# A change to a kernel

A Trainium2 kernel in raw Bass for eight cores. Each change is traced through the code before it is run; then its result is given, and at the end why.

## The inputs

From the reference program:

~~~python
D_MODEL = 1024
BATCH = 1
SEQ = 1024
DEPTH = 1
MIX_WIDTH = D_MODEL
ATTN_WIDTH = MIX_WIDTH // 2
POOL_WIDTH = MIX_WIDTH - ATTN_WIDTH
N_DIFF_HEADS = 4
DIFF_HEAD_DIM = ATTN_WIDTH // N_DIFF_HEADS // 2
DIFF_V_DIM = 2 * DIFF_HEAD_DIM
POOL_WINDOWS = (2, 4, 8, 16)
N_POOL_GROUPS = len(POOL_WINDOWS)
POOL_GROUP_DIM = POOL_WIDTH // N_POOL_GROUPS
IN_WIDTH = 3 * ATTN_WIDTH + POOL_WIDTH
FF_MULTIPLE = 256
D_FF = ((8 * D_MODEL + 3 * FF_MULTIPLE - 1) // (3 * FF_MULTIPLE)) * FF_MULTIPLE
Q_BLOCK = 128
NORM_EPS = 1e-5
kernel_name = "hymba_diffattn_multiscale_pool_block"
_drawn_inputs = setup_inputs
def setup_inputs(seed: int = 0) -> dict:
    key = jax.random.key(seed)
    ks = jax.random.split(key, 14)
    f32 = jnp.float32
    def nrm(k, shape, fan_in):
        return jax.random.normal(k, shape, f32) * (fan_in ** -0.5)
    def gain(k, shape):
        return 1.0 + 0.02 * jax.random.normal(k, shape, f32)
    return {
        "x": jax.random.normal(ks[0], (BATCH, SEQ, D_MODEL), f32),
        "norm1_g": gain(ks[1], (DEPTH, D_MODEL)),
        "w_in": nrm(ks[2], (DEPTH, D_MODEL, IN_WIDTH), D_MODEL),
        "lam_qk": 0.1 * jax.random.normal(ks[3], (DEPTH, 4, DIFF_HEAD_DIM), f32),
        "subln_g": gain(ks[4], (DEPTH, DIFF_V_DIM)),
        "pool_w": nrm(ks[5], (DEPTH, N_POOL_GROUPS, POOL_GROUP_DIM, POOL_GROUP_DIM), POOL_GROUP_DIM),
        "pool_scale": gain(ks[6], (DEPTH, POOL_WIDTH)),
        "w_out": nrm(ks[7], (DEPTH, MIX_WIDTH, D_MODEL), MIX_WIDTH),
        "norm2_g": gain(ks[8], (DEPTH, D_MODEL)),
        "w_gate": nrm(ks[9], (DEPTH, D_MODEL, D_FF), D_MODEL),
        "w_up": nrm(ks[10], (DEPTH, D_MODEL, D_FF), D_MODEL),
        "w_down": nrm(ks[11], (DEPTH, D_FF, D_MODEL), D_FF),
        "final_g": gain(ks[12], (D_MODEL,)),
    }
def setup_inputs(seed=0):
    import zlib
    import numpy as np
    out = dict(_drawn_inputs(seed))
    spreads = {}
    factors = {'lam_qk': 8.0, 'subln_g': 5.884, 'pool_scale': 5.288, 'norm2_g': 5.004, 'final_g': 2.894}
    for name, (base, spread) in spreads.items():
        noise = np.random.default_rng([zlib.crc32(name.encode()), seed]).standard_normal(out[name].shape)
        drawn = base * np.exp(spread * noise) if base else spread * noise
        out[name] = __import__('jax').numpy.asarray(drawn.astype(out[name].dtype))
    for name, factor in factors.items():
        out[name] = (out[name] * factor).astype(out[name].dtype)
    return out
~~~

## The kernel

This version passes the check below. Parts that the changes do not touch are left out, as marked.

~~~python
import math
from contextlib import ExitStack
import numpy as np
import concourse.bass as bass
from concourse import mybir
F32 = mybir.dt.float32
F32R = mybir.dt.float32r
ALU = mybir.AluOpType
ACT = mybir.ActivationFunctionType
CORES = 8
P = 128
BANK = 512
KIB = 1024
SEQ = D = 1024
HD = 64
H = G = 4
FF = 2816
NT = SEQ // P
KD = D // P
HALF = SEQ // 2
ATTN = H * P
POOL_WINDOWS = (2, 4, 8, 16)
NORM_EPS = 1e-5
LAMBDA_INIT = 0.8 - 0.6 * math.exp(-0.3 * 0)
SCALE = HD ** -0.5
# ... lines 26 to 28 left out
RUNS = 4
RUN = P // RUNS
STRETCH = SEQ // RUNS
HALO = max(POOL_WINDOWS)
SEEN = HALO + RUN
OWN = RUNS * SEEN
OTILE = OWN // 2
SPLIT = 6
FC = 256
NCH = FF // FC
FB = FC // P
GU_SLOTS, DN_SLOTS, DN_HIGH = 5, 4, 3
def hybrid_block(nc, x_all, x_cols, x_own, x_res, w_q, w_k01, w_k23, w_v, w_u, w_out, w_gu, w_dn, g1_col, g2, gf, lam,
                 subln_col, pool_w, pscale_col, q_pos, k_pos, inv_count, out):
    with ExitStack() as ctx:
        def sem(name):
            return ctx.enter_context(nc.semaphore(name))
        def at(name, offset, shape, dt=F32):
            return nc.alloc_sbuf_tensor_at(name, [P, *shape], dt, offset=offset)
        RA = 2 * KIB
        RB = RA + 64 * KIB
        RC = RB + 64 * KIB
        RD = RC + 32 * KIB
        RE = RD + 28 * KIB
        RF = RE + 16 * KIB
        xT_raw = at("xT_raw", RA, [KD, SEQ])
        xT_lo = at("xT_lo", RA, [KD, SEQ], F32R)
        xT_hi = at("xT_hi", RA + 32 * KIB, [KD, SEQ], F32R)
# ... lines 57 to 59 left out
        uT = [at(f"uT{b}", RA + 56 * KIB + b * 1536, [2, OWN]) for b in range(2)]
# ... lines 61 to 65 left out
        hTo = at("hTo", RB + 56 * KIB, [KD, OWN])
# ... lines 67 to 69 left out
        wk01_high = at("wk01_high", RC + 8 * KIB, [KD, 2 * P], F32R)
        wk23_raw = [at(f"wk{h}_raw", RC + 16 * KIB + (h - 2) * 8 * KIB, [KD, P]) for h in (2, 3)]
        wk23_low = [at(f"wk{h}_low", RC + 16 * KIB + (h - 2) * 8 * KIB, [KD, P], F32R) for h in (2, 3)]
        wk23_high = [at(f"wk{h}_high", RC + 20 * KIB + (h - 2) * 8 * KIB, [KD, P], F32R) for h in (2, 3)]
        prob = at("prob", RC, [2, 2, SEQ])
        zT = at("zT", RC + 16 * KIB, [KD, H * P])
        silu_g = at("silu_g", RC + 16 * KIB, [2, FC])
        gated = at("gated", RC + 18 * KIB, [2, FC])
# ... lines 78 to 85 stand in the diff
        attT_hi = at("attT_hi", RD, [SPLIT, H, P], F32R)
# ... lines 87 to 96 stand in the diff
        h2n = at("h2n", RE, [D])
        h2T_hi = at("h2T_hi", RE + 4 * KIB, [KD, P], F32R)
        h2T_lo = at("h2T_lo", RE + 8 * KIB, [KD, P], F32R)
        y_out = at("y_out", RE + 12 * KIB, [D])
        mask = at("mask", RF, [SEQ])
# ... lines 102 to 109 stand in the diff
        ident = at("ident", RF + 14 * KIB, [P])
        small = [RF + 14 * KIB + 512]
        def tiny(name, n):
            offset, small[0] = small[0], small[0] + 32 * -(-n // 8)
            return at(name, offset, [n])
        g1c, pscale, sub_gain = tiny("g1c", KD), tiny("pscale", G), tiny("sub_gain", 2)
        qpos, mhalf = tiny("qpos", 2), tiny("mhalf", NT)
        lam_sum, lam_exp, neg_lam = tiny("lam_sum", 2), tiny("lam_exp", 2), tiny("neg_lam", 2)
        ss_o, ms_o, rs_o = tiny("ss_o", 2), tiny("ms_o", 2), tiny("rs_o", 2)
        ss_x, ms_x, rs_x = tiny("ss_x", NT), tiny("ms_x", NT), tiny("rs_x", NT)
        smax, nbias, lsum = tiny("smax", 2 * H), tiny("nbias", 2 * H), tiny("lsum", 2 * H)
        eps_l, rl2, l1_lam, cc = tiny("eps_l", H), tiny("rl2", H), tiny("l1_lam", H), tiny("cc", H)
        ss_a, ms_a, sc_a = tiny("ss_a", H), tiny("ms_a", H), tiny("sc_a", H)
        ss_2, ms_2, rs_2 = tiny("ss_2", 2), tiny("ms_2", 2), tiny("rs_2", 2)
        ss_3, ms_3, rs_3 = tiny("ss_3", 3), tiny("ms_3", 3), tiny("rs_3", 2)
        lam_at = -(-small[0] // KIB) * KIB
# ... lines 126 to 133 stand in the diff
        dn_raw = [at(f"dn_raw{i}", o, [FB, D]) for i, o in enumerate(dn_at)]
        dn_low = [at(f"dn_low{i}", o, [FB, D], F32R) for i, o in enumerate(dn_at)]
        gu_high = [at(f"gu_high{i}", o, [KD, 2 * FC], F32R) for i, o in enumerate(gu_hi_at)]
        dn_high = [at(f"dn_high{i}", o, [FB, D], F32R) for i, o in enumerate(dn_hi_at)]
# ... lines 138 to 146 stand in the diff
            return 2 * h + half + 1
        def rooted(t):
            return 1 if t < 4 else 2 if t < 6 else 3
        WO_PARTS = (slice(4, 6), slice(0, 2), slice(2, 4), slice(6, 8))
        LAST_PARTS = (slice(0, HALF), slice(HALF, HALF + 256), slice(HALF + 256, D))
        def out_cols(cols):
            return PS[:, cols.start // BANK, cols.start % BANK:(cols.stop - 1) % BANK + 1]
        def runs(ap):
            return ap.rearrange("p (r n) -> p r n", r=RUNS)
        def u_cols(g):
            return slice(HALO - POOL_WINDOWS[g], SEEN)
        xo_here = [sem(f"xo_here{i}") for i in range(2)]
# ... lines 159 to 165 stand in the diff
        wo_here = [sem(f"wo_here{i}") for i in range(4)]
        gu_here = [[sem(f"gu_here{s}_{i}") for i in range(2)] for s in range(GU_SLOTS)]
        dn_here = [sem(f"dn_here{s}") for s in range(DN_SLOTS)]
        ident_set, mhalf_set, poolc, dvec = sem("ident_set"), sem("mhalf_set"), sem("poolc"), sem("dvec")
        sq_o, sq_o_v, pow_o, xon_ready, xo_mm, hto_a, hto_v = (
# ... lines 171 to 180 stand in the diff
        t_mm, t_hi, t_lo = sem("t_mm"), sem("t_hi"), sem("t_lo")
        z_mm, z_even, z_odd, a_mm = sem("z_mm"), sem("z_even"), sem("z_odd"), sem("a_mm")
        sq_a, sq_a_v, ms_a_ready, pow_a, an_ready, at_mm, at_hi, at_lo = (
            sem("sq_a"), sem("sq_a_v"), sem("ms_a_ready"), sem("pow_a"), sem("an_ready"), sem("at_mm"), sem("at_hi"), sem("at_lo"))
        wo_hi, wo_lo, o_mm = sem("wo_hi"), sem("wo_lo"), sem("o_mm")
        x2_ready, sq_2, pow_2, h2_ready = sem("x2_ready"), sem("sq_2"), sem("pow_2"), sem("h2_ready")
        h2_mm, h2_hi, h2_lo = sem("h2_mm"), sem("h2_hi"), sem("h2_lo")
        gu_hi, gu_lo, dn_hi, dn_lo = sem("gu_hi"), sem("gu_lo"), sem("dn_hi"), sem("dn_lo")
        gu_mm, silu_done, gated_ready, ft_mm, act_hi_ready, act_lo_ready = (
            sem("gu_mm"), sem("silu_done"), sem("gated_ready"), sem("ft_mm"), sem("act_hi_ready"), sem("act_lo_ready"))
        d_mm, y_sum, y_gain, sq_3, pow_3, out_done = (
            sem("d_mm"), sem("y_sum"), sem("y_gain"), sem("sq_3"), sem("pow_3"), sem("out_done"))
        y_ready = [sem(f"y_ready{i}") for i in range(2)]
        def halves(i):
            return slice(i * HALF, (i + 1) * HALF)
        def block_cols(i):
            return slice(i * P, (i + 1) * P)
# ... lines 198 to 201 left out
        def _(sp):
            def load_xt(n):
                k, cols = xt_part(n)
                sp.dma_start(xT_raw[:, k, cols], x_cols[k, :, cols]).then_inc(xt_here[n], 16)
            def load_wk01(i):
                ks = slice(2 * i, 2 * i + 2)
                sp.dma_start(wk01_raw[:, ks, :], w_k01[:, ks, :]).then_inc(wk_here[i], 16)
            def load_wk23(h):
# ... lines 210 to 215 stand in the diff
            load_xt(1)
            load_xt(2)
# ... lines 218 to 247 stand in the diff
                    sp.wait_ge(gu_mm, c - GU_SLOTS + 1)
                for i in range(2):
                    ks = slice(4 * i, 4 * i + 4)
                    sp.dma_start(gu_raw[c % GU_SLOTS][:, ks, :], w_gu[c, :, ks, :]).then_inc(gu_here[c % GU_SLOTS][i], 16)
            def load_dn(c):
                if c >= DN_SLOTS:
                    sp.wait_ge(d_mm, c - DN_SLOTS + 1)
                sp.dma_start(dn_raw[c % DN_SLOTS][:, :, :], w_dn[c]).then_inc(dn_here[c % DN_SLOTS], 16)
            sp.wait_ge(s_read, 2 * H)
# ... lines 257 to 266 stand in the diff
            for c in range(2, NCH):
                if c + 1 < NCH:
                    load_gu(c + 1)
                load_dn(c)
                if c == 2:
                    sp.wait_ge(h2_ready, 2)
                    sp.dma_start(gf_row[:, :], gf.to_broadcast([P, D])).then_inc(gf_here, 16)
            for i in range(2):
                sp.wait_ge(y_ready[i], 1)
                sp.dma_start(out[:, halves(i)], y_out[:, halves(i)]).then_inc(out_done, 16)
            sp.wait_ge(out_done, 32)
        @block.gpsimd
        def _(gp):
# ... lines 280 to 292 left out
            rows = slice(0, OTILE)
# ... lines 294 to 311 left out
        def _(act):
# ... lines 313 to 317 left out
            def high_wk23(h):
                act.wait_ge(wk_here[2 + h], 16)
                nc.scalar.copy(wk23_high[h - 2][:, :, :], wk23_raw[h - 2][:, :, :]).then_inc(wk_hi, 1)
            def high_xt(n):
                k, cols = xt_part(n)
                act.wait_ge(xt_here[n], 16)
                nc.scalar.activation(xT_hi[:, k, cols], xT_raw[:, k, cols], ACT.Copy, scale=g1c[:, k:k + 1]).then_inc(xt_hi, 1)
            def square_x(t):
                act.wait_ge(x_here[t], 16)
                if t >= 2:
                    act.wait_ge(sq_x, t - 1)
                nc.scalar.activation(sq_junk[t % 2][:, :], xn[:, t, :], ACT.Square, accum_out=ss_x[:, t:t + 1]).then_inc(sq_x, 1)
            def high_h(t):
                act.wait_ge(pow_x, rooted(t))
# ... lines 332 to 341 stand in the diff
                    act.wait_ge(nb_ready, i + 1)
                    nc.scalar.activation(prob[:, h % 2, r, :], prob[:, h % 2, r, :], ACT.Exp, bias=nbias[:, i:i + 1],
                                         scale=SCALE, accum_out=lsum[:, i:i + 1]).then_inc(exp_done, 1)
            def high_t(h):
                if h == 0:
                    act.wait_ge(s_mm, 2)
                for b in range(2):
                    act.wait_ge(t_mm, 2 * h + b + 1)
                    blocks = bank(T_BANK + b).rearrange("p (n c) -> p n c", c=P)
                    n = min(SPLIT - 4 * b, 4)
# ... lines 352 to 363 stand in the diff
                for g in range(G):
                    nc.scalar.activation(mix_hi[:, H + g, :], bank(Y_BANK)[:, block_cols(g)], ACT.Copy,
                                         scale=pscale[:, g:g + 1]).then_inc(y_hi, 1)
            act.wait_ge(g1_here, 16)
            high_wk01(0)
            high_xt(0)
            high_xt(1)
            high_xt(2)
# ... lines 372 to 423 stand in the diff
                if i == 3:
                    act.wait_ge(y_mm, 1)
                nc.scalar.copy(wo_high[:, WO_PARTS[i], :], wo_raw[:, WO_PARTS[i], :]).then_inc(wo_hi, 1)
            def high_gu(c, i):
                ks = slice(4 * i, 4 * i + 4)
# ... lines 429 to 433 left out
                nc.scalar.copy(gu_high[c % 2][:, ks, :], gu_raw[c % GU_SLOTS][:, ks, :]).then_inc(gu_hi, 1)
# ... lines 435 to 452 left out
            for h in range(2):
                nc.scalar.activation(a_n[:, h, :], bank(A_BANK + h)[:, 0:P], ACT.Square,
                                     accum_out=ss_a[:, h:h + 1]).then_inc(sq_a, 1)
            high_gu(0, 1)
            act.wait_ge(at_mm, 1)
            nc.scalar.activation(mix_hi[:, 0:H, :], bank(AT_BANK).rearrange("p (h c) -> p h c", c=P), ACT.Copy,
                                 scale=sub_gain[:, 0:1]).then_inc(at_hi, 1)
# ... lines 460 to 464 left out
            def square_x2(i):
                act.wait_ge(x2_ready, i + 1)
                nc.scalar.activation(y_out[:, halves(i)], x2[:, halves(i)], ACT.Square, scale=D ** -0.5,
                                     accum_out=ss_2[:, i:i + 1]).then_inc(sq_2, 1)
# ... lines 469 to 496 left out
            for i, cols in enumerate(LAST_PARTS):
                act.wait_ge(y_sum, i + 1)
                nc.scalar.activation(h2n[:, cols], x2[:, cols], ACT.Square, scale=D ** -0.5,
                                     accum_out=ss_3[:, i:i + 1]).then_inc(sq_3, 1)
# ... lines 501 to 504 left out
        def _(ve):
# ... lines 506 to 515 left out
            def low_wk23(h):
                ve.wait_ge(wk_hi, 3 + h)
                nc.vector.tensor_tensor(wk23_low[h - 2][:, :, :], wk23_raw[h - 2][:, :, :],
                                        wk23_high[h - 2][:, :, :].bitcast(F32), ALU.subtract).then_inc(wk_lo, 1)
            def low_xt(n):
                k, cols = xt_part(n)
                ve.wait_ge(xt_hi, n + 1)
                nc.vector.scalar_tensor_tensor(out=xT_lo[:, k, cols], in0=xT_raw[:, k, cols], scalar=g1c[:, k:k + 1],
                                               in1=xT_hi[:, k, cols].bitcast(F32), op0=ALU.mult,
                                               op1=ALU.subtract).then_inc(xt_lo, 1)
            def low_h(t):
                ve.wait_ge(hn_hi, t + 1)
                nc.vector.scalar_tensor_tensor(out=xn_lo[:, t, :], in0=xn[:, t, :], scalar=rs_x[:, t:t + 1],
                                               in1=xn_hi[:, t, :].bitcast(F32), op0=ALU.mult,
                                               op1=ALU.subtract).then_inc(hn_lo, 1)
            def late_h(t):
# ... lines 532 to 545 stand in the diff
                first = HALO - w + 2
                ve.wait_ge(u_ready, g + 1)
                link(nc.vector.tensor_tensor(win[0][:, :, first:SEEN], u[:, :, first:SEEN], u[:, :, first - 1:SEEN - 1], ALU.add))
                a, reach = 0, 2
                while reach < w:
                    first += reach
                    link(nc.vector.tensor_tensor(win[1 - a][:, :, first:SEEN], win[a][:, :, first:SEEN],
                                                 win[a][:, :, first - reach:SEEN - reach], ALU.add))
# ... lines 554 to 556 left out
                nc.vector.tensor_tensor(runs(resid[:, g, :]), mean, u[:, :, HALO:SEEN], ALU.subtract).then_inc(res_ready, 1)
                ve.wait_ge(res_ready, g + 1)
            def mask_max(h):
                ve.wait_ge(s_mm, h + 1)
                if h >= 2:
                    ve.wait_ge(t_mm, 2 * (h - 1))
                for r in range(2):
                    i = 2 * h + r
                    nc.vector.tensor_tensor_reduce(
                        out=prob[:, h % 2, r, :],
                        in0=PS[:, S_BANK + 2 * r:S_BANK + 2 * r + 2, :].rearrange("p b n -> p (b n)"),
                        in1=mask[:, :], scale=1.0, scalar=LOWEST, op0=ALU.add, op1=ALU.max,
                        accum_out=smax[:, i:i + 1]).then_inc(s_read, 1)
                    ve.wait_ge(s_read, i + 1)
                    nc.vector.tensor_scalar(nbias[:, i:i + 1], smax[:, i:i + 1], -SCALE, None, ALU.mult).then_inc(nb_ready, 1)
            def combine(h):
                ve.wait_ge(exp_done, 2 * h + 1)
                link(nc.vector.tensor_scalar(l1_lam[:, h:h + 1], lsum[:, 2 * h:2 * h + 1], neg_lam[:, 0:1], None, ALU.mult))
                ve.wait_ge(exp_done, 2 * h + 2)
                link(nc.vector.reciprocal(rl2[:, h:h + 1], lsum[:, 2 * h + 1:2 * h + 2]))
                link(nc.vector.tensor_tensor(cc[:, h:h + 1], rl2[:, h:h + 1], l1_lam[:, h:h + 1], ALU.mult))
                for b in range(2):
                    nc.vector.scalar_tensor_tensor(out=prob[:, h % 2, 0, halves(b)], in0=prob[:, h % 2, 1, halves(b)],
                                                   scalar=cc[:, h:h + 1], in1=prob[:, h % 2, 0, halves(b)], op0=ALU.mult,
                                                   op1=ALU.add).then_inc(att_ready, 1)
            def low_t(h):
                for b in range(2):
                    n = min(SPLIT - 4 * b, 4)
                    ve.wait_ge(t_hi, 3 * h + (3 if b else 1))
                    blocks = bank(T_BANK + b).rearrange("p (n c) -> p n c", c=P)[:, 0:n, :]
                    nc.vector.tensor_tensor(attT_lo[:, 4 * b:4 * b + n, h, :], blocks,
                                            attT_hi[:, 4 * b:4 * b + n, h, :].bitcast(F32), ALU.subtract).then_inc(t_lo, 1)
            low_wk01(0)
            low_xt(0)
            low_xt(1)
            low_xt(2)
# ... lines 593 to 665 stand in the diff
            ve.wait_ge(inv_here, 16)
            pooling(0)
            pooling(1)
            def low_wo(i):
                ve.wait_ge(wo_hi, i + 1)
                nc.vector.tensor_tensor(wo_low[:, WO_PARTS[i], :], wo_raw[:, WO_PARTS[i], :],
                                        wo_high[:, WO_PARTS[i], :].bitcast(F32), ALU.subtract).then_inc(wo_lo, 1)
# ... lines 673 to 694 left out
            for h in range(2, H):
                nc.vector.tensor_tensor_reduce(out=h2n[:, block_cols(h)], in0=a_n[:, h, :], in1=a_n[:, h, :],
                                               scale=1.0, scalar=0.0, op0=ALU.mult, op1=ALU.add,
                                               accum_out=ss_a[:, h:h + 1]).then_inc(sq_a_v, 1)
# ... lines 699 to 773 left out
        def _(pe):
            def three(dst, a_hi, a_lo, b_hi, b_lo, start, stop):
                nc.tensor.matmul(dst, a_hi, b_hi, start=start, stop=False)
                nc.tensor.matmul(dst, a_hi, b_lo, start=False, stop=False)
                return nc.tensor.matmul(dst, a_lo, b_hi, start=False, stop=stop)
            def two_halves(banks, a_hi, a_lo, b_hi, b_lo, start, stop):
                for a, b, first, last in ((a_hi, b_hi, start, False), (a_hi, b_lo, False, False), (a_lo, b_hi, False, stop)):
                    mm = [nc.tensor.matmul(bank(banks + i), a, b[:, halves(i)], start=first, stop=last) for i in range(2)]
# ... lines 782 to 785 left out
            def transpose_own():
                pe.wait_ge(xon_ready, 2)
                for b in range(4):
                    for i in range(2):
                        for a in range(2):
                            c0 = i * OWN + a * OTILE
                            tr = nc.tensor.transpose(bank(XO_BANK + b)[:, c0:c0 + OTILE], xo[0:OTILE, a, block_cols(2 * b + i)],
                                                     ident[0:OTILE, 0:OTILE])
                    tr.then_inc(xo_mm, 1)
            def first_keys():
                four = [(h, half) for h in range(2) for half in range(2)]
                for half in range(2):
                    pe.wait_ge(wk_hi, 1)
                    pe.wait_ge(xt_hi, half + 1)
                    for h in range(2):
                        nc.tensor.matmul(bank(K_BANK[h, half]), wk01_high[:, 0, block_cols(h)], xT_hi[:, 0, halves(half)],
                                         start=True, stop=False)
                pe.wait_ge(wk_lo, 1)
                for h, half in four:
                    nc.tensor.matmul(bank(K_BANK[h, half]), wk01_low[:, 0, block_cols(h)], xT_hi[:, 0, halves(half)],
                                     start=False, stop=False)
                pe.wait_ge(xt_lo, 2)
                for h, half in four:
# ... lines 809 to 814 stand in the diff
                        mm = three(bank(K_BANK[h, half]), wk01_high[:, k, block_cols(h)], wk01_low[:, k, block_cols(h)],
# ... lines 816 to 863 stand in the diff
                    for i in range(4):
# ... lines 865 to 879 stand in the diff
                pe.wait_ge(pool_here, 32)
                for g in range(G):
                    mm = nc.tensor.matmul(bank(Y_BANK)[:, block_cols(g)], pw[:, g, :], resid[:, g, :], start=True, stop=True)
                mm.then_inc(y_mm, 1)
# ... lines 884 to 911 stand in the diff
            def att_h(d):
                dst = bank(d % 2).rearrange("p (h q) -> p h q", h=H)
                for kb in range(NT):
                    if d == 0:
                        if kb % 4 == 0:
                            pe.wait_ge(t_lo, 2 * (H - 1) + kb // 4 + 1)
                        if kb < SPLIT:
                            pe.wait_ge(hn_lo, kb + 1)
                        else:
                            pe.wait_ge(hn_late, kb - SPLIT + 1)
# ... lines 922 to 926 left out
                    else:
                        mm = nc.tensor.matmul(dst[:, :, q0:P], xn[:, kb, ds], attT_late[:, kb - SPLIT, :, q0:P],
                                              start=False, stop=kb == NT - 1)
                mm.then_inc(z_mm, 1)
            def values(d):
                z_copied(d)
                for h in range(H):
                    mm = nc.tensor.matmul(bank(A_BANK + h)[:, 0:P], zT[:, d, block_cols(h)], wv[:, d, block_cols(h)],
# ... lines 935 to 1053 left out
    rows = lay(x)[0]
# ... lines 1055 to 1101 left out
~~~

## The check

Each version is built for the chip and then run in the instruction-level simulator with its race detector on. The run must end, and the outputs must be finite and agree with the reference within bounds. A version can fail by a data race, a semaphore race, a deadlock, NaN or inf, wrong values, a read of memory that it has not written, or a refusal by the build. The simulator fills memory that was never written with NaN and refuses most reads of bytes that still belong to an earlier tile.

## Change 1, to the kernel above

~~~diff
--- before.py
+++ after.py
@@ -78,8 +78,8 @@
         act_hi = at("act_hi", RC + 20 * KIB, [2, FC], F32R)
         act_lo = at("act_lo", RC + 22 * KIB, [2, FC], F32R)
         a_n = at("a_n", RC + 28 * KIB, [H, P])
-        sq_junk = [at("sq_junk0", RD, [D]), at("sq_junk1", RD + 8 * KIB, [D])]
-        kpos = at("kpos", RD + 4 * KIB, [SEQ])
+        sq_junk = [at("sq_junk0", RD, [D]), at("sq_junk1", RD + 4 * KIB, [D])]
+        kpos = at("kpos", RD + 8 * KIB, [SEQ])
         xo_junk_v = at("xo_junk_v", RD + 12 * KIB, [D])
         xo = at("xo", RD + 16 * KIB, [2, D])
         xo_junk = at("xo_junk", RD + 24 * KIB, [D])
@@ -87,10 +87,8 @@
         attT_late = at("attT_late", RD + 12 * KIB, [NT - SPLIT, H, P])
         attT_lo = at("attT_lo", RD + 16 * KIB, [SPLIT, H, P], F32R)
         x2 = at("x2", RD + 24 * KIB, [D])
-        k_at = [RD, RD + 8 * KIB, RC + 16 * KIB, RC + 24 * KIB]
-        kT_f = [at(f"kT_f{h}", o, [SEQ]) for h, o in enumerate(k_at)]
-        kT_lo = [at(f"kT_lo{h}", o, [SEQ], F32R) for h, o in enumerate(k_at)]
-        kT_hi = [at(f"kT_hi{h}", o + 4 * KIB, [SEQ], F32R) for h, o in enumerate(k_at)]
+        k_at = [RD, RD + 4 * KIB, RC + 16 * KIB, RC + 20 * KIB]
+        kT = [at(f"kT{h}", o, [SEQ]) for h, o in enumerate(k_at)]
         wq = at("wq", RE, [H, KD, P])
         wu = [at(f"wu{g}", RE + g * 4 * KIB, [KD, P]) for g in range(G)]
         wv = at("wv", RE, [KD, ATTN])
@@ -102,8 +100,7 @@
         g2_row = at("g2_row", RF, [D])
         gf_row = at("gf_row", RF, [D])
         rs_row = at("rs_row", RF + 4 * KIB, [SEQ])
-        qT_hi = at("qT_hi", RF + 8 * KIB, [H, P], F32R)
-        qT_lo = at("qT_lo", RF + 10 * KIB, [H, P], F32R)
+        qT = at("qT", RF + 8 * KIB, [H, P])
         mix_hi = at("mix_hi", RF + 4 * KIB, [KD, P], F32R)
         mix_lo = at("mix_lo", RF + 8 * KIB, [KD, P], F32R)
         inv_cnt = at("inv_cnt", RF + 12 * KIB, [G, P])
@@ -126,8 +123,8 @@
         lam_in = at("lam_in", lam_at, [4, HD])
         lam_pr = at("lam_pr", lam_at + KIB, [2, HD])
         gu_at = [RC, RB, RB + 16 * KIB, RA, RA + 16 * KIB]
-        dn_at = [RD, RD + 8 * KIB, RA + 32 * KIB, RA + 40 * KIB]
-        gu_hi_at = [RB + 32 * KIB, RB + 48 * KIB]
+        dn_at = [RB + 56 * KIB, RB + 48 * KIB, RA + 32 * KIB, RA + 40 * KIB]
+        gu_hi_at = [RB + 32 * KIB, RD]
         dn_hi_at = [RD + 16 * KIB, RA + 48 * KIB, RA + 56 * KIB]
         gu_raw = [at(f"gu_raw{i}", o, [KD, 2 * FC]) for i, o in enumerate(gu_at)]
         gu_low = [at(f"gu_low{i}", o, [KD, 2 * FC], F32R) for i, o in enumerate(gu_at)]
@@ -138,9 +135,9 @@
         PS = ctx.enter_context(nc.psum_tensor("PS", [P, 8, BANK], F32))
         def bank(b):
             return PS[:, b, :]
-        K_BANK = {(0, 0): 0, (0, 1): 1, (1, 0): 2, (1, 1): 3, (2, 0): 7, (2, 1): 4, (3, 0): 7, (3, 1): 4}
-        XO_BANK, Q_BANK, RS_BANK, S_BANK, T_BANK = 4, 4, 5, 0, 5
-        U_BANK = (7, 4)
+        K_BANK = {(0, 0): 0, (0, 1): 1, (1, 0): 2, (1, 1): 3, (2, 0): 4, (2, 1): 5, (3, 0): 4, (3, 1): 5}
+        XO_BANK, Q_BANK, S_BANK, T_BANK = 4, 6, 0, 6
+        RS_BANK, U_BANK = (7, 5), (4, 5)
         Y_BANK, AT_BANK, A_BANK, H2_BANK, GU_BANK, FT_BANK = 7, 6, 2, 6, 2, 4
         WARM_BANK = 7
         def k_done(h, half):
@@ -159,7 +156,7 @@
         x_here = [sem(f"x_here{t}") for t in range(NT)]
         xt_here = [sem(f"xt_here{n}") for n in range(KD + 1)]
         g1_here, consts_here, pool_here, inv_here = sem("g1_here"), sem("consts_here"), sem("pool_here"), sem("inv_here")
-        wq_here = [sem(f"wq_here{i}") for i in range(2)]
+        wq_here = [sem(f"wq_here{h}") for h in range(H)]
         wu_here = [sem(f"wu_here{g}") for g in range(G)]
         wk_here = [sem(f"wk_here{i}") for i in range(6)]
         wv_here, x2_here, g2_here, gf_here = sem("wv_here"), sem("x2_here"), sem("g2_here"), sem("gf_here")
@@ -171,10 +168,9 @@
             sem("sq_o"), sem("sq_o_v"), sem("pow_o"), sem("xon_ready"), sem("xo_mm"), sem("hto_a"), sem("hto_v"))
         sq_x, pow_x, rs_mm, rs_row_ready = sem("sq_x"), sem("pow_x"), sem("rs_mm"), sem("rs_row_ready")
         xt_hi, xt_lo, hn_hi, hn_lo, hn_late = sem("xt_hi"), sem("xt_lo"), sem("hn_hi"), sem("hn_lo"), sem("hn_late")
-        q_mm, qt_hi, qt_lo, u_mm, u_ready = sem("q_mm"), sem("qt_hi"), sem("qt_lo"), sem("u_mm"), sem("u_ready")
+        q_mm, qt_ready, u_mm, u_ready = sem("q_mm"), sem("qt_ready"), sem("u_mm"), sem("u_ready")
         lam_ready, lam_a, mask_ready = sem("lam_ready"), sem("lam_a"), sem("mask_ready")
-        wk_hi, wk_lo, k_mm, kt_f, kt_hi, kt_lo = (
-            sem("wk_hi"), sem("wk_lo"), sem("k_mm"), sem("kt_f"), sem("kt_hi"), sem("kt_lo"))
+        wk_hi, wk_lo, k_mm, kt_ready = sem("wk_hi"), sem("wk_lo"), sem("k_mm"), sem("kt_ready")
         s_mm, s_read, nb_ready, exp_done, att_ready = (
             sem("s_mm"), sem("s_read"), sem("nb_ready"), sem("exp_done"), sem("att_ready"))
         res_ready, y_mm, y_hi, y_lo = sem("res_ready"), sem("y_mm"), sem("y_hi"), sem("y_lo")
@@ -210,6 +206,8 @@
                 sp.dma_start(wk23_raw[h - 2][:, :, :], w_k23[h - 2]).then_inc(wk_here[2 + h], 16)
             def load_x(t):
                 sp.dma_start(xn[:, t, :], x_all[t * P:(t + 1) * P, :]).then_inc(x_here[t], 16)
+            def load_wq(h):
+                sp.dma_start(wq[:, h, :, :], w_q[:, h, :, :]).then_inc(wq_here[h], 16)
             sp.dma_start(g1c[:, :], g1_col).then_inc(g1_here, 16)
             load_wk01(0)
             load_xt(0)
@@ -218,30 +216,31 @@
             for i in range(1, 4):
                 load_wk01(i)
                 load_xt(2 * i + 1)
-                if i == 3:
-                    for j in range(2):
-                        sp.dma_start(xo[0:OTILE, j, :], x_own[j * OTILE:(j + 1) * OTILE, :]).then_inc(xo_here[j], 16)
                 load_xt(2 * i + 2)
-            for i in range(2):
-                sp.dma_start(wq[:, 2 * i:2 * i + 2, :, :], w_q[:, 2 * i:2 * i + 2, :, :]).then_inc(wq_here[i], 16)
+            for j in range(2):
+                sp.dma_start(xo[0:OTILE, j, :], x_own[j * OTILE:(j + 1) * OTILE, :]).then_inc(xo_here[j], 16)
             load_wk23(2)
             for t in range(NT):
                 load_x(t)
-            load_wk23(3)
+            load_wq(0)
+            sp.dma_start(kpos[:, :], k_pos.to_broadcast([P, SEQ])).then_inc(consts_here, 16)
+            sp.dma_start(qpos[:, 0:1], q_pos).then_inc(consts_here, 16)
             sp.dma_start(lam_in[:, :, :], lam.to_broadcast([P, 4, HD])).then_inc(consts_here, 16)
             sp.dma_start(sub_gain[:, 1:2], subln_col).then_inc(consts_here, 16)
-            sp.dma_start(qpos[:, 0:1], q_pos).then_inc(consts_here, 16)
-            sp.dma_start(kpos[:, :], k_pos.to_broadcast([P, SEQ])).then_inc(consts_here, 16)
+            load_wq(1)
+            load_wk23(3)
+            load_wq(2)
+            load_wq(3)
             sp.dma_start(inv_cnt[:, :, :], inv_count.to_broadcast([P, G, P])).then_inc(inv_here, 16)
             sp.dma_start(pscale[:, :], pscale_col).then_inc(pool_here, 16)
             sp.dma_start(pw[:, :, :], pool_w).then_inc(pool_here, 16)
-            sp.wait_ge(q_mm, 1)
             for g in range(G):
+                sp.wait_ge(q_mm, g + 1)
                 sp.dma_start(wu[g][:, :, :], w_u[:, g, :, :]).then_inc(wu_here[g], 16)
             sp.wait_ge(k_mm, 2 * H)
             for i in range(4):
                 sp.dma_start(wo_raw[:, WO_PARTS[i], :], w_out[:, WO_PARTS[i], :]).then_inc(wo_here[i], 16)
-            sp.wait_ge(u_mm, 2)
+            sp.wait_ge(u_mm, G)
             sp.dma_start(wv[:, :, :], w_v).then_inc(wv_here, 16)
             def load_gu(c):
                 if c >= GU_SLOTS:
@@ -257,10 +256,11 @@
             sp.dma_start(g2_row[:, :], g2.to_broadcast([P, D])).then_inc(g2_here, 16)
             sp.wait_ge(t_mm, 2 * H)
             load_gu(0)
+            sp.wait_ge(y_mm, 1)
+            load_dn(0)
             sp.wait_ge(z_mm, KD)
             sp.dma_start(x2[:, :], x_res).then_inc(x2_here, 16)
             load_gu(1)
-            load_dn(0)
             load_gu(2)
             load_dn(1)
             sp.wait_ge(o_mm, 2)
@@ -332,10 +332,11 @@
                 nc.scalar.activation(xn_hi[:, t, :], xn[:, t, :], ACT.Copy, scale=rs_x[:, t:t + 1]).then_inc(hn_hi, 1)
             def copy_rs(i):
                 act.wait_ge(rs_mm, i + 1)
-                nc.scalar.copy(rs_row[:, halves(i)], bank(RS_BANK + i)).then_inc(rs_row_ready, 1)
-            def high_kt(h, half):
-                act.wait_ge(kt_f, k_done(h, half))
-                nc.scalar.copy(kT_hi[h][:, halves(half)], kT_f[h][:, halves(half)]).then_inc(kt_hi, 1)
+                nc.scalar.copy(rs_row[:, halves(i)], bank(RS_BANK[i])).then_inc(rs_row_ready, 1)
+            def copy_q(first, last):
+                act.wait_ge(q_mm, last + 1)
+                nc.scalar.copy(qT[:, first:last + 1, :], bank(Q_BANK)[:, first * P:(last + 1) * P].rearrange(
+                    "p (h c) -> p h c", c=P)).then_inc(qt_ready, last + 1 - first)
             def exps(h):
                 for r in range(2):
                     i = 2 * h + r
@@ -352,12 +353,12 @@
                     nc.scalar.copy(attT_hi[:, 4 * b:4 * b + n, h, :], blocks[:, 0:n, :]).then_inc(t_hi, 1)
                     if n < 4:
                         nc.scalar.copy(attT_late[:, :, h, :], blocks[:, n:4, :]).then_inc(t_hi, 1)
-            def copy_u(b):
-                act.wait_ge(u_mm, b + 1)
-                for i in range(2):
-                    seen = u_cols(2 * b + i)
-                    nc.scalar.copy(runs(uT[b][:, i, :])[:, :, seen],
-                                   runs(bank(U_BANK[b])[:, i * OWN:(i + 1) * OWN])[:, :, seen]).then_inc(u_ready, 1)
+            def copy_u(g):
+                act.wait_ge(u_mm, g + 1)
+                b, i = divmod(g, 2)
+                seen = u_cols(g)
+                nc.scalar.copy(runs(uT[b][:, i, :])[:, :, seen],
+                               runs(bank(U_BANK[b])[:, i * OWN:(i + 1) * OWN])[:, :, seen]).then_inc(u_ready, 1)
             def high_y():
                 act.wait_ge(y_mm, 1)
                 act.wait_ge(pool_here, 32)
@@ -372,52 +373,46 @@
             for i in range(1, 4):
                 high_wk01(i)
                 high_xt(2 * i + 1)
-                if i == 3:
-                    act.wait_ge(xo_here[0], 16)
-                    nc.scalar.activation(xo_junk[0:OTILE, :], xo[0:OTILE, 0, :], ACT.Square,
-                                         accum_out=ss_o[0:OTILE, 0:1]).then_inc(sq_o, 1)
                 high_xt(2 * i + 2)
+            act.wait_ge(xo_here[0], 16)
+            nc.scalar.activation(xo_junk[0:OTILE, :], xo[0:OTILE, 0, :], ACT.Square,
+                                 accum_out=ss_o[0:OTILE, 0:1]).then_inc(sq_o, 1)
+            high_wk23(2)
+            for t in range(4):
+                square_x(t)
             for b in range(2):
                 act.wait_ge(xo_mm, b + 1)
                 for i in range(2):
                     k = 2 * b + i
                     nc.scalar.activation(hTo[:, k, :], bank(XO_BANK + b)[:, i * OWN:(i + 1) * OWN], ACT.Copy,
                                          scale=g1c[:, k:k + 1]).then_inc(hto_a, 1)
-            high_wk23(2)
-            for t in range(6):
+            for t in range(4, NT):
                 square_x(t)
-            act.wait_ge(q_mm, 1)
-            nc.scalar.copy(qT_hi[:, :, :], bank(Q_BANK).rearrange("p (h c) -> p h c", c=P)).then_inc(qt_hi, 1)
-            square_x(6)
             high_h(0)
-            square_x(7)
-            high_h(1)
             copy_rs(0)
             copy_rs(1)
-            high_kt(0, 0)
-            high_kt(0, 1)
-            high_wk23(3)
-            high_kt(1, 0)
-            high_kt(1, 1)
+            copy_q(0, 0)
+            high_h(1)
             act.wait_ge(lam_ready, 1)
             nc.scalar.activation(lam_exp[:, :], lam_sum[:, :], ACT.Exp).then_inc(lam_a, 1)
+            copy_q(1, 1)
+            exps(0)
+            high_wk23(3)
             high_h(2)
-            exps(0)
-            high_kt(2, 0)
-            high_kt(2, 1)
+            exps(1)
+            copy_q(2, 3)
             high_h(3)
             high_t(0)
-            exps(1)
             high_h(4)
-            high_kt(3, 0)
-            high_kt(3, 1)
             exps(2)
+            high_h(5)
             high_t(1)
-            high_h(5)
             copy_u(0)
             exps(3)
+            copy_u(1)
+            copy_u(2)
             high_t(2)
-            copy_u(1)
+            copy_u(3)
             high_t(3)
             def high_wo(i):
                 act.wait_ge(wo_here[i], 16)
@@ -532,14 +527,10 @@
                 ve.wait_ge(pow_x, rooted(t))
                 nc.vector.tensor_scalar(xn[:, t, :], xn[:, t, :], rs_x[:, t:t + 1], None, ALU.mult).then_inc(hn_late, 1)
             def scaled_kt(h, half):
-                ve.wait_ge(k_mm, k_done(h, half if h < 2 else 1))
+                ve.wait_ge(k_mm, k_done(h, 1 if h == 2 else half))
                 ve.wait_ge(rs_row_ready, half + 1)
-                nc.vector.tensor_tensor(kT_f[h][:, halves(half)], bank(K_BANK[h, half]), rs_row[:, halves(half)],
-                                        ALU.mult).then_inc(kt_f, 1)
-            def low_kt(h, half):
-                ve.wait_ge(kt_hi, k_done(h, half))
-                nc.vector.tensor_tensor(kT_lo[h][:, halves(half)], kT_f[h][:, halves(half)],
-                                        kT_hi[h][:, halves(half)].bitcast(F32), ALU.subtract).then_inc(kt_lo, 1)
+                nc.vector.tensor_tensor(kT[h][:, halves(half)], bank(K_BANK[h, half]), rs_row[:, halves(half)],
+                                        ALU.mult).then_inc(kt_ready, 1)
             def pooling(g):
                 w = POOL_WINDOWS[g]
                 u = runs(uT[g // 2][:, g % 2, :])
@@ -593,73 +584,60 @@
             for i in range(1, 4):
                 low_wk01(i)
                 low_xt(2 * i + 1)
-                if i == 3:
-                    ve.wait_ge(xo_here[1], 16)
-                    nc.vector.tensor_tensor_reduce(out=xo_junk_v[0:OTILE, :], in0=xo[0:OTILE, 1, :], in1=xo[0:OTILE, 1, :],
-                                                   scale=1.0, scalar=0.0, op0=ALU.mult, op1=ALU.add,
-                                                   accum_out=ss_o[0:OTILE, 1:2]).then_inc(sq_o_v, 1)
                 low_xt(2 * i + 2)
+            ve.wait_ge(xo_here[1], 16)
+            nc.vector.tensor_tensor_reduce(out=xo_junk_v[0:OTILE, :], in0=xo[0:OTILE, 1, :], in1=xo[0:OTILE, 1, :],
+                                           scale=1.0, scalar=0.0, op0=ALU.mult, op1=ALU.add,
+                                           accum_out=ss_o[0:OTILE, 1:2]).then_inc(sq_o_v, 1)
             ve.wait_ge(pow_o, 1)
             for i in range(2):
                 nc.vector.tensor_scalar(xo[0:OTILE, i, :], xo[0:OTILE, i, :], rs_o[0:OTILE, i:i + 1], None,
                                         ALU.mult).then_inc(xon_ready, 1)
+            low_wk23(2)
             for b in range(2, 4):
                 ve.wait_ge(xo_mm, b + 1)
                 for i in range(2):
                     k = 2 * b + i
                     nc.vector.tensor_scalar(hTo[:, k, :], bank(XO_BANK + b)[:, i * OWN:(i + 1) * OWN], g1c[:, k:k + 1], None,
                                             ALU.mult).then_inc(hto_v, 1)
-            low_wk23(2)
-            ve.wait_ge(qt_hi, 1)
-            nc.vector.tensor_tensor(qT_lo[:, :, :], bank(Q_BANK).rearrange("p (h c) -> p h c", c=P),
-                                    qT_hi[:, :, :].bitcast(F32), ALU.subtract).then_inc(qt_lo, 1)
+            for t in range(SPLIT, NT):
+                late_h(t)
+            low_h(0)
+            for h in range(2):
+                for half in range(2):
+                    scaled_kt(h, half)
             ve.wait_ge(consts_here, 16 * 4)
             nc.vector.tensor_scalar(mask[:, :], kpos[:, :], qpos[:, 0:1], MASKED, ALU.is_gt, ALU.mult).then_inc(mask_ready, 1)
-            low_h(0)
-            low_h(1)
-            for t in range(SPLIT, NT):
-                late_h(t)
-            ve.wait_ge(mask_ready, 1)
-            scaled_kt(0, 0)
-            scaled_kt(0, 1)
-            low_kt(0, 0)
-            scaled_kt(1, 0)
-            low_kt(0, 1)
-            scaled_kt(1, 1)
-            low_wk23(3)
-            low_kt(1, 0)
-            low_kt(1, 1)
-            scaled_kt(2, 0)
-            scaled_kt(2, 1)
             for r in range(2):
                 link(nc.vector.tensor_tensor(lam_pr[:, r, :], lam_in[:, 2 * r, :], lam_in[:, 2 * r + 1, :], ALU.mult))
                 link(nc.vector.reduce_sum(lam_sum[:, r:r + 1], lam_pr[:, r, :], mybir.AxisListType.X))
             nc.vector.tensor_scalar(sub_gain[:, 0:1], sub_gain[:, 1:2], 1.0 - LAMBDA_INIT, None, ALU.mult).then_inc(lam_ready, 1)
             ve.wait_ge(lam_ready, 1)
+            ve.wait_ge(mask_ready, 1)
             mask_max(0)
             ve.wait_ge(lam_a, 1)
             link(nc.vector.tensor_scalar(neg_lam[:, 1:2], lam_exp[:, 1:2], -LAMBDA_INIT, None, ALU.add))
             link(nc.vector.tensor_tensor(neg_lam[:, 0:1], neg_lam[:, 1:2], lam_exp[:, 0:1], ALU.subtract))
+            low_h(1)
+            combine(0)
+            low_wk23(3)
+            scaled_kt(2, 0)
+            scaled_kt(2, 1)
+            mask_max(1)
             low_h(2)
-            low_kt(2, 0)
-            combine(0)
-            low_kt(2, 1)
-            mask_max(1)
+            combine(1)
+            low_t(0)
             low_h(3)
-            low_t(0)
-            combine(1)
             scaled_kt(3, 0)
+            mask_max(2)
+            low_h(4)
+            combine(2)
             scaled_kt(3, 1)
-            mask_max(2)
-            low_kt(3, 0)
-            low_kt(3, 1)
-            low_h(4)
             low_t(1)
-            combine(2)
+            mask_max(3)
             low_h(5)
-            mask_max(3)
+            combine(3)
             low_t(2)
-            combine(3)
             low_t(3)
             l1 = lsum[:, :].rearrange("p (h r) -> p h r", r=2)[:, :, 0]
             nc.vector.scalar_tensor_tensor(out=eps_l[:, :], in0=l1, scalar=NORM_EPS, in1=l1, op0=ALU.mult, op1=ALU.mult)
@@ -809,6 +787,8 @@
                     nc.tensor.matmul(bank(K_BANK[h, half]), wk01_high[:, 0, block_cols(h)], xT_lo[:, 0, halves(half)],
                                      start=False, stop=False)
                 for k in range(1, KD):
+                    if k == KD - 1:
+                        transpose_own()
                     pe.wait_ge(wk_lo, k // 2 + 1)
                     pe.wait_ge(xt_lo, k + 2)
                     for h, half in four:
@@ -816,48 +796,41 @@
                                    xT_hi[:, k, halves(half)], xT_lo[:, k, halves(half)], False, k == KD - 1)
                         if k == KD - 1:
                             mm.then_inc(k_mm, 1)
-                    if k == 5:
-                        transpose_own()
-            def keys(h, half):
-                dst = bank(K_BANK[h, half])
+            def keys(h, half, first=0, last=KD):
                 pe.wait_ge(wk_lo, 3 + h)
+                for k in range(first, last):
+                    mm = three(bank(K_BANK[h, half]), wk23_high[h - 2][:, k, :], wk23_low[h - 2][:, k, :],
+                               xT_hi[:, k, halves(half)], xT_lo[:, k, halves(half)], k == 0, k == KD - 1)
+                if last == KD:
+                    mm.then_inc(k_mm, 1)
+            def queries(h):
+                pe.wait_ge(wq_here[h], 16)
                 for k in range(KD):
-                    mm = three(dst, wk23_high[h - 2][:, k, :], wk23_low[h - 2][:, k, :], xT_hi[:, k, halves(half)],
-                               xT_lo[:, k, halves(half)], k == 0, k == KD - 1)
-                mm.then_inc(k_mm, 1)
-            def queries():
-                pe.wait_ge(hto_a, 4)
-                pe.wait_ge(hto_v, 4)
-                for h in range(H):
-                    pe.wait_ge(wq_here[h // 2], 16)
-                    for k in range(KD):
-                        mm = nc.tensor.matmul(bank(Q_BANK)[:, block_cols(h)], wq[:, h, k, :], runs(hTo[:, k, :])[:, :, HALO:SEEN],
-                                              start=k == 0, stop=k == KD - 1)
+                    mm = nc.tensor.matmul(bank(Q_BANK)[:, block_cols(h)], wq[:, h, k, :], runs(hTo[:, k, :])[:, :, HALO:SEEN],
+                                          start=k == 0, stop=k == KD - 1)
                 mm.then_inc(q_mm, 1)
             def spread_roots(i):
                 pe.wait_ge(pow_x, rooted(4 * i + 3))
                 for j in range(4):
                     t = 4 * i + j
-                    tr = nc.tensor.transpose(bank(RS_BANK + i)[:, block_cols(j)], rs_x[:, t:t + 1].to_broadcast([P, P]), ident[:, :])
+                    tr = nc.tensor.transpose(bank(RS_BANK[i])[:, block_cols(j)], rs_x[:, t:t + 1].to_broadcast([P, P]), ident[:, :])
                 tr.then_inc(rs_mm, 1)
             def scores(h):
-                pe.wait_ge(kt_f, 4)
-                pe.wait_ge(qt_lo, 1)
+                pe.wait_ge(qt_ready, h + 1)
                 if h > 0:
                     pe.wait_ge(s_read, 2 * h)
                 for half in range(2):
-                    pe.wait_ge(kt_lo, 2 * h + half + 1)
-                    for a, b, first, last in ((qT_hi, kT_hi[h], True, False), (qT_hi, kT_lo[h], False, False),
-                                              (qT_lo, kT_hi[h], False, True)):
-                        for r in range(2):
-                            rows = slice(r * HD, (r + 1) * HD)
-                            mm = nc.tensor.matmul(bank(S_BANK + 2 * r + half), a[rows, h, :], b[rows, halves(half)],
-                                                  start=first, stop=last)
+                    pe.wait_ge(kt_ready, k_done(max(h, 1), 1))
+                    for r in range(2):
+                        rows = slice(r * HD, (r + 1) * HD)
+                        mm = nc.tensor.matmul(bank(S_BANK + 2 * r + half), qT[rows, h, :], kT[h][rows, halves(half)],
+                                              start=True, stop=True)
                 mm.then_inc(s_mm, 1)
             def transpose_att(h):
                 for b in range(2):
                     pe.wait_ge(att_ready, 2 * h + b + 1)
                     if h == 0:
+                        pe.wait_ge(qt_ready, H)
                         pe.wait_ge(rs_row_ready, 2)
                     else:
                         pe.wait_ge(t_lo, 2 * (h - 1) + b + 1)
@@ -865,15 +838,16 @@
                         tr = nc.tensor.transpose(bank(T_BANK + b)[:, block_cols(i)], prob[:, h % 2, 0, block_cols(4 * b + i)],
                                                  ident[:, :])
                     tr.then_inc(t_mm, 1)
-            def pool_in(b):
-                for i in range(2):
-                    g = 2 * b + i
-                    seen = u_cols(g)
-                    pe.wait_ge(wu_here[g], 16)
-                    dst = runs(bank(U_BANK[b])[:, i * OWN:(i + 1) * OWN])[:, :, seen]
-                    for k in range(KD):
-                        mm = nc.tensor.matmul(dst, wu[g][:, k, :], runs(hTo[:, k, :])[:, :, seen],
-                                              start=k == 0, stop=k == KD - 1)
+            def pool_in(g):
+                b, i = divmod(g, 2)
+                seen = u_cols(g)
+                pe.wait_ge(wu_here[g], 16)
+                if i == 1:
+                    pe.wait_ge(u_ready, g)
+                dst = runs(bank(U_BANK[b])[:, i * OWN:(i + 1) * OWN])[:, :, seen]
+                for k in range(KD):
+                    mm = nc.tensor.matmul(dst, wu[g][:, k, :], runs(hTo[:, k, :])[:, :, seen],
+                                          start=k == 0, stop=k == KD - 1)
                 mm.then_inc(u_mm, 1)
             def pool_out():
                 pe.wait_ge(res_ready, G)
@@ -884,28 +858,37 @@
             pe.wait_ge(ident_set, 1)
             keep_warm(16)
             first_keys()
-            queries()
+            pe.wait_ge(hto_a, 2)
+            keys(2, 0)
             pe.wait_ge(hto_v, 4)
-            keys(2, 0)
             spread_roots(0)
+            pe.wait_ge(hto_a, 4)
             spread_roots(1)
-            pe.wait_ge(qt_lo, 1)
-            keys(2, 1)
+            queries(0)
+            pe.wait_ge(rs_row_ready, 2)
+            keys(2, 1, 0, 2)
             scores(0)
-            pe.wait_ge(kt_f, k_done(2, 0))
-            keys(3, 0)
+            pe.wait_ge(qt_ready, 1)
+            queries(1)
+            keys(2, 1, 2)
             scores(1)
+            pe.wait_ge(qt_ready, 2)
+            queries(2)
+            queries(3)
+            pe.wait_ge(kt_ready, k_done(2, 0))
+            keys(3, 0, 0, 2)
             transpose_att(0)
-            pe.wait_ge(kt_f, k_done(2, 1))
+            keys(3, 0, 2)
+            scores(2)
             keys(3, 1)
-            scores(2)
             transpose_att(1)
-            pe.wait_ge(kt_f, k_done(3, 0))
+            pe.wait_ge(kt_ready, k_done(3, 0))
             pool_in(0)
             scores(3)
+            pool_in(1)
+            pool_in(2)
             transpose_att(2)
-            pe.wait_ge(kt_f, k_done(3, 1))
-            pool_in(1)
+            pool_in(3)
             transpose_att(3)
             def z_copied(d):
                 pe.wait_ge(z_odd if d % 2 else z_even, d // 2 + 1)
~~~

### Trace

1. Hunks in order.
- SBUF map: sq_junk1 moves to RD+4K and kpos to RD+8K. kT_f/kT_hi/kT_lo become one fp32 kT[h] at RD, RD+4K, RC+16K, RC+20K. qT replaces qT_hi/qT_lo at RF+8K. dn slots 0 and 1 move to RB+56K and RB+48K, gu_high1 to RD.
- PSUM: keys 2 and 3 use banks 4, 5; Q is 6; T is 6, 7; RS is (7, 5); U is (4, 5).
- Semaphores: wq_here per head; qt_ready and kt_ready replace five others; q_mm, u_mm now reach 4.
- SP: load order, load_wq per head, wu after each q_mm, load_dn(0) after y_mm.
- ACT: copy_rs banks, copy_q, copy_u per group, new order.
- DVE: scaled_kt writes kT, low_kt gone, new order.
- PE: transpose_own moved to k=7, keys split, queries per head, fp32 scores, pool_in per group, new order.

2. Does transpose_own at k==7 deadlock? It waits `xon_ready, 2`, produced by DVE after all low_xt and `pow_o`. Those need ACT's high_xt and sq_o, which wait only on DMAs issued without a PE wait. The gpsimd power lines are left out. No printed edge returns to PE.

3. Banks 4 to 7 after the transposes. ACT drains 4, then 5 (hto_a 2, 4); DVE drains 6, 7 (hto_v 4). keys(2,0) into 4 follows `pe.wait_ge(hto_a, 2)`. spread_roots(0) into 7 follows hto_v 4. spread_roots(1) into 5 follows hto_a 4. queries(0) into 6 follows both. `pe.wait_ge(rs_row_ready, 2)` precedes keys(2,1) into 5, so copy_rs has left it. No collision here.

4. Q bank 6 is shared by four groups and read by ACT between them. queries(1) is preceded by qt_ready 1, queries(2) by qt_ready 2; copy_q(2,3) waits q_mm 4. Each `start` clears bits over the bank, but each head's group ends before the next starts, and data stays. transpose_att(0) waits `qt_ready, H` before using bank 6; bank 7 is covered by rs_row_ready 2.

5. `.then_inc(qt_ready, last + 1 - first)` is 1, 1, then 2. Is an increment of 2 by an ACT copy legal? The Trainium skill's key constraints say compute semaphores step by 1, while every printed compute increment was 1. That page does not say whether the builder refuses another value. Counting works: 1, 2, 4, with waits at 1, 2, 3, 4 all met by one producer, in order. This remains a risk, not a shown fault.

6. kT against the square junk. sq_junk0 and sq_junk1 are RD..RD+4K and RD+4K..RD+8K, exactly kT0 and kT1. DVE's late_h(6) waits `pow_x, rooted(6)`, that is 3, before any scaled_kt; rs_x for t=6, 7 needs both last squares. kpos at RD+8K..12K meets neither junk buffer nor xo_junk_v at RD+12K.

7. kT2 covers wk2_raw and wk2_low, kT3 covers wk2_high (RC+20K..24K). For h=2, `k_done(h, 1 if h == 2 else half)` is 6 for both halves, so keys(2,0) and keys(2,1) are complete. For h=3 the waits are 7 and 8, later still. wk3 lies at RC+24K and above, untouched.

8. attT_hi [6,4,128] fp32 is 12 KiB from RD: blocks 0 to 3 overlap kT0 and kT1, blocks 4, 5 overlap kpos. high_t(0) waits `s_mm, 2`, so scores 0 and 1 are finished. kpos's reader sets mask_ready, which DVE waits for before mask_max(0); att_ready and t_mm follow from that.

9. Score operands: qT[rows,h,:] is [64,128] fp32 and kT[h][rows,...] is [64,512] fp32, both written, both starting at partition 0 or 64. Row tiles r=0 and r=1 write banks half and 2+half, so different row tiles never share a bank at once. kt_ready thresholds: h=0 and 1 wait 4, h=2 waits 6, h=3 waits 8. scores(0) thus starts only after all four reads of banks 0 to 3. Native fp32 drops no term of the former split.

10. Wait cycle over heads. scores(1) needs qt_ready 2: ACT copy_q(1,1), behind lam_ready; DVE sets that after scaled_kt(1,1), needing k_mm 4 and rs_row_ready 2. scores(1) also needs s_read 2 from mask_max(0), after s_mm 1. Then low_wk23(3) needs wk_hi 6, issued after exps(0), which mask_max(0) feeds. scaled_kt(2,1) needs k_mm 6, reached before scores(1). copy_q(2,3) after exps(1) needs nb from mask_max(1), needing s_mm 2. All advance.

11. Middle and last heads. transpose_att(0) needs att_ready from combine(0). keys(3,0) into bank 4 follows kt_ready 5, and its tail resumes the open group: transposes used 6, 7 only. scaled_kt(3,0) waits k_mm 7, then mask_max(2) s_mm 3; scores(2) needs s_read 4, kt_ready 6. keys(3,1) into bank 5 follows that 6. scaled_kt(3,1) waits k_mm 8, reached before transpose_att(1), whose t_lo 1, 2 come from low_t(0) earlier on DVE. low_t(1) then waits t_hi 4 and 6, from high_t(1), before copy_u(0) on ACT. scores(3) needs kt_ready 8, s_read 6. No ring.

12. Pool groups. pool_in(0) into bank 4 follows kt_ready 7. pool_in(1) waits u_ready 1, so ACT has left bank 4. pool_in(2) into 5 follows scores(3)'s kt_ready 8. pool_in(3) waits u_ready 3; copy_u(2) precedes high_t(2) on ACT, while t_mm 6 precedes pool_in(3) on PE. copy_u(3) follows high_t(2). uT at RA+56K overlays xT_hi k=6, whose last reader keys(3,1) precedes u_mm 1.

13. wu[g] overlays wq head g exactly (4 KiB each); SP waits q_mm g+1. wv waits `u_mm, G`, now 4 increments. Counts agree.

14. dn slot 0 covers RB+56K..64K, including hTo (6 KiB). load_dn(0) waits y_mm 1, after SP's u_mm G; hTo's readers are done. The owner of the last 2 KiB is left out. Slot 1 at RB+48K and gu_high1 at RD are filled after `z_mm, KD`, when att_h has finished with attT; gu_high1 ends at RD+16K where dn_high0 begins, gu_high0 ends at RB+48K.

15. Y bank 7 is now the second T bank. pool_out waits res_ready 4, which DVE raises after low_t(3), itself waiting t_hi 12, so ACT and DVE have both read it. A banks 4, 5 come after z copies; those lines are left out, but att_h(0) already needs t_lo 8.

16. Weighing: no printed wait or overlap fails. The remaining doubts are the increment by 2 and unseen tenants of RB+48K..64K. The riskiest new access is kT0/kT1 under attT_hi, closed by `act.wait_ge(s_mm, 2)`. The forecast is a pass.

Verdict before the run: it passes the check (chance of passing: 80 in 100).

### Result

The version passed the check. It also gave the right result on a Trainium2 chip.

## Why change 1 passed

A near version failed with a data race:

~~~text
PsumBankConflict: PSUM bank conflict (core 0): Activation READ(PS) and the earlier PE WRITE(PS) both use PSUM bank 6, partitions 0-31, and nothing orders them: the earlier instruction is PE instruction #224 and engine Activation is only synchronized with PE instructions through #216.
Prior Instruction I-1354 :  PE Matmult out=[dt.float32@PS_set+3456:[[4096, 128], [1, 128]]] in=[dt.float32@hTo_63_set+1360:[[1536, 128], [48, 4], [1, 32]], dt.float32@wq_95_set+3968:[[4096, 128], [1, 128]]] start_tensor_calc=False stop_tensor_calc=True tile_size=(128, 128) tile_position=(0, 0)  update:S[q_mm]++1
[cut]
~~~

From that version to this one:

~~~diff
--- before.py
+++ after.py
@@ -334,7 +334,8 @@
                 act.wait_ge(rs_mm, i + 1)
                 nc.scalar.copy(rs_row[:, halves(i)], bank(RS_BANK[i])).then_inc(rs_row_ready, 1)
-            def copy_q(h):
-                act.wait_ge(q_mm, h + 1)
-                nc.scalar.copy(qT[:, h, :], bank(Q_BANK)[:, block_cols(h)]).then_inc(qt_ready, 1)
+            def copy_q(first, last):
+                act.wait_ge(q_mm, last + 1)
+                nc.scalar.copy(qT[:, first:last + 1, :], bank(Q_BANK)[:, first * P:(last + 1) * P].rearrange(
+                    "p (h c) -> p h c", c=P)).then_inc(qt_ready, last + 1 - first)
             def exps(h):
                 for r in range(2):
@@ -391,15 +392,14 @@
             copy_rs(0)
             copy_rs(1)
-            copy_q(0)
+            copy_q(0, 0)
             high_h(1)
             act.wait_ge(lam_ready, 1)
             nc.scalar.activation(lam_exp[:, :], lam_sum[:, :], ACT.Exp).then_inc(lam_a, 1)
-            copy_q(1)
+            copy_q(1, 1)
             exps(0)
             high_wk23(3)
             high_h(2)
             exps(1)
-            copy_q(2)
-            copy_q(3)
+            copy_q(2, 3)
             high_h(3)
             high_t(0)
@@ -843,4 +843,6 @@
                 seen = u_cols(g)
                 pe.wait_ge(wu_here[g], 16)
+                if i == 1:
+                    pe.wait_ge(u_ready, g)
                 dst = runs(bank(U_BANK[b])[:, i * OWN:(i + 1) * OWN])[:, :, seen]
                 for k in range(KD):
@@ -867,7 +869,9 @@
             keys(2, 1, 0, 2)
             scores(0)
+            pe.wait_ge(qt_ready, 1)
             queries(1)
             keys(2, 1, 2)
             scores(1)
+            pe.wait_ge(qt_ready, 2)
             queries(2)
             queries(3)
~~~

The riskiest spot is bank 6, which now holds four query groups that PE writes one after another while ACT copies them out. The skill's PSUM page says two engines may not touch one bank and quadrant at once, whatever the columns. The message applies that rule.

In the near version, `copy_q(2)` waited `q_mm` 3 and read head 2's columns while `queries(3)` could still be writing the same bank. The message names PE instruction #224: output offset 3456 is bank 6, column 384, and weight offset 3968 is head 3, k = 7. ACT was synchronized through #216, eight matmuls earlier, which is the end of `queries(2)`. The reader is therefore likely `copy_q(2)`.

Here `copy_q(2, 3)` waits `q_mm` 4, so every query write has finished. Earlier heads are kept apart from the other side: `pe.wait_ge(qt_ready, 1)` precedes `queries(1)` and `pe.wait_ge(qt_ready, 2)` precedes `queries(2)`, although `scores(0)` and `scores(1)` already wait for those same values. Bank sharing between `pool_in` and `copy_u` is guarded alike by `pe.wait_ge(u_ready, g)`; the message does not mention that pair, so a failure there is not run.

The trace in hindsight. Step 4 decided it: it paired each ACT copy of bank 6 with the next query group, and `copy_q(2, 3)` with `q_mm` 4. Step 12 did the same for the pool banks. 

The result settles step 5's doubt: the build accepted an ACT increment of 2, and the chip result was right, although the skill's key constraints give compute semaphores a step of 1. The run also met no fault from the unseen tenants of RB+48K to 64K in step 14.

Steps 2 and 6 rest on left-out gpsimd lines for `pow_o` and `pow_x`. Step 15 rests on left-out lines for `pooling` of the last two groups and the later copies.

To carry over. When a change makes several matmul groups share one PSUM bank and quadrant and copies them out one at a time, check every copy against the next group's writes to that bank and quadrant: disjoint columns do not separate them, so either the copy waits for the last group or the next group waits for the copy.
